# A change to a kernel

A Trainium2 kernel in raw Bass. Each change is traced through the code before it is run; then its result is given, and at the end why.

## The inputs

From the reference program:

~~~python
D_MODEL = 1024
BATCH = 1
SEQ = 512
DEPTH = 1
D_MIX = D_MODEL
D_MLSTM = D_MIX // 2
D_POOL = D_MIX - D_MLSTM
N_MLSTM_HEADS = 4
HEAD_DIM = D_MLSTM // N_MLSTM_HEADS
POOL_WINDOWS = (2, 4, 8, 16)
N_POOL_GROUPS = len(POOL_WINDOWS)
POOL_GROUP_DIM = D_POOL // N_POOL_GROUPS
N_DIRS = 2
N_GATE_COLS = N_DIRS * 2 * N_MLSTM_HEADS
D_IN_PROJ = 4 * D_MLSTM + N_GATE_COLS + D_POOL
D_FF = 4 * D_MODEL
CHUNK = 128
EPS = 1e-6
SSD_EXPAND = 2
D_INNER = SSD_EXPAND * D_MODEL
SSD_HEAD_DIM = 64
SSD_HEADS = D_INNER // SSD_HEAD_DIM
SSD_GROUPS = 4
SSD_HEADS_PER_GROUP = SSD_HEADS // SSD_GROUPS
SSD_STATE = 128
SSD_CONV = 4
SSD_CHUNK = 128
SSD_CONV_DIM = D_INNER + 2 * SSD_GROUPS * SSD_STATE
MLA_HEADS = 16
MLA_Q_LORA = 256
MLA_KV_LORA = 128
MLA_NOPE = 64
MLA_ROPE = 32
MLA_QK_DIM = MLA_NOPE + MLA_ROPE
MLA_V_DIM = 64
MLA_WIDTH = MLA_HEADS * MLA_V_DIM
ROPE_THETA = 10000.0
ATTN_Q_BLOCK = 128
D_FF_2 = 2816
FFN_CONV = 3
NORM_EPS = 1e-6
OFF_Z = D_INNER
def setup_inputs(seed=0):
    out = dict(first_inputs(seed))
    for name, value in second_inputs(seed + 1).items():
        if name != "x":
            out[name + "_2"] = value
    return out
def setup_inputs(seed=0):
    import zlib
    import numpy as np
    out = dict(_drawn_inputs(seed))
    spreads = {}
    factors = {'b_igate': 8.0,
     'g_head': 4.433,
     'norm_mix_g_2': 3.298,
     'conv_ssd_b_2': 4.123,
     'ssd_norm_g_2': 19.63,
     'q_a_norm_g_2': 8.0,
     'kv_a_norm_g_2': 8.0,
     'q_norm_g_2': 8.0,
     'k_norm_g_2': 8.0,
     'gate_b_2': 8.0,
     'norm_ffn_g_2': 11.54,
     'conv_ffn_b_2': 12.9,
     'd_skip_2': 42.096}
    for name, (base, spread) in spreads.items():
        noise = np.random.default_rng([zlib.crc32(name.encode()), seed]).standard_normal(out[name].shape)
        drawn = base * np.exp(spread * noise) if base else spread * noise
        out[name] = __import__('jax').numpy.asarray(drawn.astype(out[name].dtype))
    for name, factor in factors.items():
        out[name] = (out[name] * factor).astype(out[name].dtype)
    return out
~~~

## The kernel

This version passes the check below. Parts that the changes do not touch are left out, as marked.

~~~python
import numpy as np
import concourse.bass as bass
import concourse.mybir as mybir
P = 128
S = 512
D = 1024
KT = D // P
TOK = S // P
EPS = 1e-6
H1, DH = 4, 128
G1 = 36
WINDOWS = (2, 4, 8, 16)
SSD_H, SSD_P, SSD_G, XS_T, BC_T, TAPS = 32, 64, 4, 16, 8, 4
QH, QK, NOPE, ROPE, VD = 16, 96, 64, 32, 64
HU = 8
UP_T, TAPS_F = 22, 3
PAD = 8
SLAB = 16 * P
SLOTS = 3
PHASES = [("u", 2), ("q", 2), ("k", 2), ("v", 2), ("o", 2), ("out", 4), ("ff1a", 8), ("ff2a", 8), ("ff1b", 8),
# ... lines 21 to 31 stand in the diff
SLAB0, SLABS, FREED, PLACE, _freed, _freed_wide = {}, {}, {}, [], 0, 2
for _name, _whole, _first, _n in PLAN:
    SLAB0[_name], SLABS[_name] = len(PLACE), _n
    PLACE += range(STORED[_whole] + _first, STORED[_whole] + _first + _n)
    if _name in WIDE:
        FREED[_name], _freed_wide = _freed_wide, _freed_wide + _n
# ... lines 38 to 43 stand in the diff
                  ("a_log", 1), ("d_skip", 16), ("ssd_g", 16), ("qa_g", 2), ("kva_g", 1),
                  ("gate_b", 16), ("g_ffn2", 8), ("convf_w", 132), ("convf_b", 44)]:
    COLS[_name] = N_COLS
    N_COLS += _n
SH1, SC1, GT1, SH2, SC2, GT2 = (8 * n for n in range(6))
def build(nc, x_d, slabs_d, ada_d, cols_d, gate_w_d, pool_w_d, consts_d, inv_d, rope_d, qkg_d, out_d):
    f32, f32r, bf16 = mybir.dt.float32, mybir.dt.float32r, mybir.dt.bfloat16
    ALU, ACT, AX = mybir.AluOpType, mybir.ActivationFunctionType, mybir.AxisListType
    base = (nc.sbuf_base + 31) // 32 * 32
    K = 1024
    def at(name, shape, dt, offset):
        return nc.alloc_sbuf_tensor_at(name, [P] + shape, dt, offset=base + offset)
    x = at("x", [KT, S], f32, 0)
    raw = at("raw", [SLOTS, SLAB], f32, 16 * K)
    w_lo = at("w_lo", [SLOTS, SLAB], f32r, 16 * K)
    w_hi = at("w_hi", [SLOTS, SLAB], f32r, 40 * K)
    h = at("h", [2 * KT, S], f32r, 64 * K)
    h_hi, h_lo = h[:, 0:KT, :], h[:, KT:, :]
    A = 96 * K
    Z = A + 106 * K
    cols = at("cols", [N_COLS], f32, Z)
    consts = at("consts", [4, P], f32, Z + 1920)
    ident, keep_up, keep_low, causal = (consts[:, n, :] for n in range(4))
# ... lines 67 to 71 left out
    small = at("small", [16], f32, Z + 4224)
    eps, c_act = small[:, 0:1], small[:, 8:16]
# ... lines 74 to 76 left out
    kr_col = at("kr_col", [TOK, ROPE], f32, Z + 5312)
# ... lines 78 to 143 left out
    ys_hi = at("ys_hi", [XS_T, S], f32r, 64 * K)
    ys_lo = at("ys_lo", [XS_T, S], f32r, A)
    mix = at("mix", [8, S], f32, A + 32 * K)
    gm = at("gm", [8, S], f32, A + 88 * K)
# ... lines 148 to 164 stand in the diff
    rs_x_col, rs_col = small[:, 8:8 + TOK], small[:, 12:12 + TOK]
    spill_x = nc.dram_tensor("spill_x", (P, KT, S), f32, kind="Internal").ap()
    p3 = [at(f"p3_{n}", [1280], f32, place) for n, place in enumerate((80 * K, A + 48 * K))]
    pt = [at(f"pt_{n}", [1280], f32, (85, 90)[n] * K) for n in range(2)]
    mx = at("mx", [2, 3, TOK], f32, 95 * K + 768)
    att = at("att", [QH, S], f32r, A + 56 * K)
# ... lines 171 to 178 left out
    banks = [nc.alloc_psum_tensor(f"bank{n}", [P, S], f32) for n in range(8)]
    sems = {}
    def sem(name):
        if name not in sems:
            sems[name] = nc.alloc_semaphore(name)
        return sems[name]
    def col(name, n=0, first=0, rows=P):
        return cols[first:first + rows, bass.ds(COLS[name] + n, 1)]
    class Steps:
        def __init__(self, eng, name):
            self.eng, self.sem, self.n = eng, sem(name), 0
        def __call__(self, ins):
            self.n += 1
            ins.then_inc(self.sem, 1)
            self.eng.wait_ge(self.sem, self.n)
        def tell(self, ins, name, value):
            ins.then_inc(sem(name), 1)
            self.eng.wait_ge(sem(name), value)
# ... lines 197 to 212 left out
    def diagonals(a, back):
        first, wide = (P, a[:, 2 * P:]) if back else (7 * P, a[:, 0:8 * P])
        wide = wide.rearrange("p (r c) -> p r c", r=2)
# ... lines 216 to 222 left out
    def group_square(pair):
        return xbc[:, XS_T + (SSD_G if pair % 4 else 0) + pair // 4, :]
    def score_place(j):
        return ((1, 0), (2, 0), (6, 0), (2, 384))[j]
# ... lines 227 to 232 stand in the diff
        def _(sp):
            sp.dma_start(cols[:], cols_d).then_inc(sem("cols_in"), 16)
            for k in range(0, KT, 4):
                sp.dma_start(x[:, k:k + 4, :], x_d[:, k:k + 4, :]).then_inc(sem("x_in"), 16)
            sp.dma_start(consts[:], consts_d).then_inc(sem("consts_in"), 16)
            sp.dma_start(gw[:], gate_w_d).then_inc(sem("gate_w_in"), 16)
            for n in range(N_SLABS):
                if n == 1:
                    sp.wait_ge(sem("ada_in6"), 16)
                if n == 3:
                    sp.wait_ge(sem("gates_done"), 1)
                    sp.dma_start(pool_w[:], pool_w_d).then_inc(sem("pool_w_in"), 16)
                if n == SLAB0["out"] + 1:
                    sp.wait_ge(sem("ada_used"), 3 * KT)
                    for k in range(0, KT, 4):
                        sp.dma_start(x[:, k:k + 4, :], x_d[:, k:k + 4, :]).then_inc(sem("x_in"), 16)
                if n == SLAB0["xbc"] + 1:
                    sp.wait_ge(sem("bank_free_wide"), FREED["ff2b"] + KT)
# ... lines 251 to 262 stand in the diff
            sp.wait_ge(sem("out_sent"), 16 * KT)
        @block.scalar
        def _(act):
            do = Steps(act, "act_step")
            n_sq, n_root = 0, 0
            def fn(out, in_, f, **kw):
                return act.activation(out, in_, f, **kw)
            def tile_ready(name, t):
                act.wait_ge(sem("tile_done"), 2 * SLAB0[name] + t + 1)
            def free(ins, name, t):
                do.tell(ins, "bank_free", FREED[name] + t + 1)
            def weight_head(n):
# ... lines 275 to 281 stand in the diff
                    if n_sq >= 2:
                        act.wait_ge(sem("sq_used"), n_sq - 1)
                    n_sq += 1
                    do.tell(fn(buf[:, (n_sq - 1) % 2, :], tile, ACT.Square), "sq_ready", n_sq)
# ... lines 286 to 443 left out
            act.wait_ge(sem("bank_free"), FREED["misc"] + 2)
# ... lines 445 to 486 left out
            def half_tanh(pair):
                act.wait_ge(sem("tile_done"), 2 * SLAB0["z"] + pair + 1)
# ... lines 489 to 491 left out
            def exponentials(hd):
# ... lines 493 to 496 left out
                for nth, (j, lo, hi, used) in enumerate(paired(0)):
                    if hd >= 4:
                        act.wait_ge(sem("pv2_done"), TOK * (hd // 2 - 2) + nth + 1)
# ... lines 500 to 526 left out
            for t in range(16):
                tile_ready("gates", t)
                if t >= 12:
                    act.wait_ge(sem("ys_split"), 4 * (t - 11))
                free(fn(mix[:, t, :] if t < 8 else gm[:, t - 8, :], banks[t % 2][:], ACT.Sigmoid, bias=col("gate_b", t)),
                     "gates", t)
                if t % 2:
# ... lines 534 to 572 stand in the diff
                    else:
# ... lines 574 to 593 stand in the diff
                    hd = step
                    if hd >= 2:
                        act.wait_ge(sem("p3_turned"), hd - 1)
                    for i, lo, hi, used in spans(1):
                        act.wait_ge(sem("max_made"), TOK * hd + i + 1)
                        do.tell(fn(p3[hd % 2][:, used:used + hi], banks[i][:, 0:hi], ACT.Exp,
                                   scale=q_scale[:, TOK * (hd // HU) + i, hd % HU:hd % HU + 1],
                                   bias=mx[:, hd % 2, 1, i:i + 1], accum_out=mx[:, hd % 2, 2, i:i + 1]),
                                "p3_made", TOK * hd + i + 1)
                if step:
                    hd = step - 1
                    place = pt[hd % 2]
                    act.wait_ge(sem("p3_turned"), hd + 1)
                    if hd >= 2:
                        act.wait_ge(sem("pv3_done"), hd // 2)
# ... lines 609 to 614 stand in the diff
                if n >= 4:
                    for m in (2 * n - 8, 2 * n - 7):
                        unscaled_head(4, m, u4_hi, col("g_ffn2", m), ("bank_free", FREED["wo"]))
# ... lines 618 to 621 left out
            act.wait_ge(sem("bank_free"), FREED["upa"] + 2)
            for name, pairs, down, rest in (("upa", range(16), "downa", 8), ("upb", range(16, UP_T), "downb", 2)):
                for pair in pairs:
                    if pair:
                        weight_head(SLAB0[name] + pair - pairs[0] + 2)
                        for m in range(2):
# ... lines 628 to 631 left out
                            free(fn(facc[:, m, :], up_banks[pair][m][:], ACT.Identity, scale=col("convf_w", TAPS_F * tile + TAPS_F - 1),
                                    bias=col("convf_b", tile)), name, t)
# ... lines 634 to 638 left out
        def _(dve):
            do = Steps(dve, "dve_step")
            n_root = 0
            def free(ins, name, t, which="bank_free"):
# ... lines 643 to 649 stand in the diff
                return dve.tensor_tensor(lo, src, hi.bitcast(f32), ALU.subtract)
            def inverse_root(buf):
# ... lines 652 to 658 left out
            def add_to_x(name, gate=None, wide=False, total=0, between=None, weighted=None, unscaled=None):
                for m in range(KT):
# ... lines 661 to 663 left out
                    dve.wait_ge(sem("tile_done"), 2 * s + (2 if wide else m % 2 + 1))
                    bank = banks[(2 if wide else 0) + m % 2]
# ... lines 666 to 903 left out
                    dve.wait_ge(sem("bank_free"), FREED[up] + t + 1)
# ... lines 905 to 913 left out
                dve.wait_ge(sem("tile_done"), 2 * SLAB0[name] + 2)
# ... lines 915 to 919 left out
            dve.wait_ge(sem("bank_free"), FREED["misc"] + 4)
# ... lines 921 to 950 left out
            for n in range(XS_T + BC_T):
                dve.wait_ge(sem("bank_free"), FREED["xbc"] + n + 1)
# ... lines 953 to 974 left out
            def gated_pair(pair):
                y = xbc[:, pair, :]
                dve.wait_ge(sem("pv2_done"), TOK * (pair + 1))
# ... lines 978 to 985 left out
            def masked_scores(g):
                for j, lo, hi, used in sorted(paired(0), key=lambda block_row: block_row[0] != 2):
                    bank, first = score_place(j)
# ... lines 989 to 1020 left out
            for g in range(SSD_G):
                dve.wait_ge(sem("group_root"), g + 1)
                do(dve.reciprocal(rs_g[:, g, :], rs_g[:, g, :]))
                for k in range(4 * g, 4 * g + 4):
                    do(dve.scalar_tensor_tensor(zt[:], xbc[:, k, :], col("ssd_g", k), rs_g[:, g, :], ALU.mult, ALU.mult))
                    do.tell(split(ys_hi[:, k, :], ys_lo[:, k, :], zt[:]), "ys_split", k + 1)
# ... lines 1027 to 1033 stand in the diff
            half = ROPE // 2
            cos, sin = rope[:, 0, :, :], rope[:, 1, :, :]
            def gains(keys):
                return (qk_g[:, keys, first:first + half].unsqueeze(1).to_broadcast([P, TOK, half]) for first in (NOPE, NOPE + half))
# ... lines 1038 to 1040 left out
            for keys, table in ((1, k_rope), (0, q_rope)):
# ... lines 1042 to 1046 left out
                if keys:
                    dve.wait_ge(sem("gain_turned"), 1)
                    squared = q_rope[:, 0, :, :]
                    do(dve.tensor_tensor(squared, kr_col[:], kr_col[:], ALU.mult))
                    do(dve.tensor_reduce(k_sum, squared, AX.X, ALU.add))
                    do(dve.tensor_tensor(table[:, 0, :, :], table[:, 0, :, :], kr_col[:], ALU.mult))
# ... lines 1053 to 1118 stand in the diff
                    top, bias = (mx[:, hd % 2, n, i:i + 1] for n in range(2))
                    do(dve.tensor_reduce(top, banks[i][:, 0:hi], AX.X, ALU.max))
                    do.tell(dve.tensor_scalar(bias, top, q_scale[:, TOK * (hd // HU) + i, hd % HU:hd % HU + 1], -1.0,
                                              ALU.mult, ALU.mult), "max_made", TOK * hd + i + 1)
            maxima(0)
            for step in range(QH + 2):
                if step < QH:
                    hd = step
                    for half in range(2):
                        totals = mx[:, hd % 2, 2, 2 * half:2 * half + 2]
                        dve.wait_ge(sem("p3_made"), TOK * hd + 2 * half + 2)
# ... lines 1130 to 1132 left out
                    dve.wait_ge(sem("pv3_done"), pair + 1)
                    do.tell(dve.tensor_copy(ao[:], banks[7][:]), "pair_taken", pair + 1)
                if step + 1 < QH:
# ... lines 1136 to 1141 stand in the diff
                do(dve.tensor_tensor(mix[:, m, :], mix[:, m, :], mt[:], ALU.add))
# ... lines 1143 to 1148 stand in the diff
            modulated(4, lambda k: col("g_ffn2", k), slab=SLAB0["upa"])
            first_tiles("upa", [fpad[:, m, TAPS_F - 1:TAPS_F - 1 + S] for m in range(2)])
            for up, pairs in (("upa", range(16)), ("upb", range(16, UP_T))):
                for pair in pairs:
                    place = pair - pairs[0]
                    if pair:
                        weight_tail(SLAB0[up] + place + 2)
                    for m in range(2):
                        dve.wait_ge(sem("bank_free"), FREED[up] + 2 * place + m + 1)
# ... lines 1158 to 1174 left out
            for m in range(KT):
                dve.wait_ge(sem("tile_done"), 2 * SLAB0["downb"] + m + 1)
# ... lines 1177 to 1181 left out
        def _(pool):
# ... lines 1183 to 1188 left out
            for g, size in enumerate(WINDOWS):
                pool.wait_ge(sem("bank_free"), FREED["u"] + g + 1)
# ... lines 1191 to 1204 left out
            for hd in range(QH):
                for i, lo, hi, used in spans(1):
# ... lines 1207 to 1209 left out
                    pool.tensor_scalar(part, part, total, 1.0, ALU.mult, ALU.mult).then_inc(sem("p3_scaled"), 1)
        @block.tensor
        def _(pe):
            n_sq = 0
            def three(out, w, a, start, stop):
                pe.matmul(out, w[0], a[0], start=start, stop=False)
                pe.matmul(out, w[0], a[1], start=False, stop=False)
                return pe.matmul(out, w[1], a[0], start=False, stop=stop)
            def weights(slab, tile, n=1):
                part = slice(P * tile, P * (tile + n))
                return w_hi[:, slab % SLOTS, part], w_lo[:, slab % SLOTS, part]
            def product(name, hi, lo, kt=KT, slabs=None, stage=None, between=None, made=None):
                wide = name in WIDE
                bank0, which = (2, "bank_free_wide") if wide else (0, "bank_free")
                for n in range(SLABS[name]) if slabs is None else slabs:
                    slab = SLAB0[name] + n
                    if n == 1 and between is not None:
                        between()
                    pe.wait_ge(sem("w_split"), slab + 1)
                    if n == 0 and stage is not None:
                        if FREED[name]:
                            pe.wait_ge(sem("bank_free"), FREED[name])
                        for k in range(KT):
                            pe.wait_ge(sem("h_ready"), KT * (stage - 1) + k + 1)
                            for m in range(2):
                                last = three(banks[m][:], weights(slab, KT * m + k), (hi[:, k, :], lo[:, k, :]), k == 0,
                                             k == KT - 1)
                                if k == KT - 1:
                                    last.then_inc(sem("tile_done"), 1)
                        continue
                    for m in range(1 if wide else 2):
                        t = n if wide else 2 * n + m
                        if FREED[name] + t > 1:
                            pe.wait_ge(sem(which), FREED[name] + t - 1)
                        for k in range(kt):
                            if t == 0 and made is not None:
                                pe.wait_ge(sem(made[0]), made[1] + k + 1)
                            last = three(banks[bank0 + t % 2][:], weights(slab, (16 if wide else KT) * m + k),
                                         (hi[:, k, :], lo[:, k, :]), k == 0, k == kt - 1)
                        last.then_inc(sem("tile_done"), 2 if wide else 1)
# ... lines 1250 to 1260 left out
            def spread(column, name):
                for t in range(TOK):
                    last = pe.matmul(root_bank[:, P * t:P * t + P], column[:, t:t + 1].to_broadcast([P, P]), ident, start=True, stop=True)
                last.then_inc(sem(name), 1)
# ... lines 1265 to 1269 left out
                pe.wait_ge(sem("w_split"), slab + 1)
# ... lines 1271 to 1278 left out
                last.then_inc(sem("tile_done"), 2)
                pe.wait_ge(sem("w_split"), slab + 2)
                pe.wait_ge(sem("bank_free"), FREED[name])
# ... lines 1282 to 1286 left out
                            last.then_inc(sem("tile_done"), 1)
# ... lines 1288 to 1309 left out
                pe.wait_ge(sem("w_split"), slab + 1)
                pe.wait_ge(sem("bank_free"), FREED[name] + t - 1)
                for k in range(KT):
                    last = three(banks[m][:], weights(slab, KT * m + k), (h_hi[:, k, :], h_lo[:, k, :]), k == 0, k == KT - 1)
                last.then_inc(sem("tile_done"), 1)
            def value_tile(name, m):
                slab = SLAB0[name]
                pe.wait_ge(sem("w_split"), slab + 1)
                pe.wait_ge(sem("bank_free"), FREED[name] + m - 1)
# ... lines 1319 to 1323 left out
                last.then_inc(sem("tile_done"), 1)
# ... lines 1325 to 1334 left out
            pe.wait_ge(sem("w_split"), 1)
# ... lines 1336 to 1343 left out
                        last.then_inc(sem("tile_done"), 1)
# ... lines 1345 to 1385 left out
            pe.wait_ge(sem("bank_free"), FREED["v_0"] + 2)
# ... lines 1387 to 1399 left out
                        pe.wait_ge(sem("bank_free"), FREED["k_1"] + 2)
# ... lines 1401 to 1421 left out
                pe.wait_ge(sem("w_split"), slab + 1)
# ... lines 1423 to 1427 left out
                    pe.wait_ge(sem("bank_free"), FREED["out"])
# ... lines 1429 to 1434 left out
                                last.then_inc(sem("tile_done"), 1)
# ... lines 1436 to 1441 left out
                    pe.wait_ge(sem("bank_free"), FREED["out"] + 2 * n + m - 1)
# ... lines 1443 to 1445 left out
                    last.then_inc(sem("tile_done"), 1)
# ... lines 1447 to 1493 left out
            def group_scores(g):
                pe.wait_ge(sem("xbc_ready"), XS_T + SSD_G + g + 1)
                for j, lo, hi, used in sorted(spans(0), key=lambda block_row: block_row[0] != 2):
                    if g == 0 and j == 0:
                        pe.wait_ge(sem("bank_free"), FREED["xbc"] + XS_T + BC_T)
# ... lines 1499 to 1502 left out
                    bank, first = score_place(j)
# ... lines 1504 to 1507 left out
            def z_tile(pair):
                slab, m = SLAB0["z"] + pair // 2, pair % 2
                pe.wait_ge(sem("w_split"), slab + 1)
                if pair:
                    pe.wait_ge(sem("bank_free"), FREED["z"] + pair)
                for k in range(KT):
                    last = three(banks[0][:], weights(slab, KT * m + k), (h3_hi[:, k, :], h3_lo[:, k, :]), k == 0, k == KT - 1)
                last.then_inc(sem("tile_done"), 1)
            def pair_values(pair):
# ... lines 1517 to 1520 left out
                for nth, (j, lo, hi, used) in enumerate(paired(0)):
# ... lines 1522 to 1526 left out
                    last.then_inc(sem("pv2_done"), 1)
# ... lines 1528 to 1548 left out
                group_means([SSD_G - 1])
            group_means(range(SSD_G - 1))
            pe.wait_ge(sem("bank_free"), FREED["gates"])
# ... lines 1552 to 1592 stand in the diff
            pe.wait_ge(sem("heads_ready"), 16)
            def scores(hd):
                for i, lo, hi, used in spans(1):
                    if hd:
                        pe.wait_ge(sem("p3_made"), TOK * (hd - 1) + i + 1)
# ... lines 1598 to 1600 left out
            def turn_probabilities(hd):
                if hd:
                    pe.wait_ge(sem("pt_made"), hd)
                for i, lo, hi, used in spans(1):
                    pe.wait_ge(sem("p3_scaled"), TOK * hd + i + 1)
                    for j in range(i + 1):
                        bank, first = ((4, 0), (5, 0), (6, 0), (5, 384))[j]
# ... lines 1608 to 1621 left out
            for step in range(QH + 2):
                if step < QH:
                    scores(step)
                if step >= 3 and step % 2:
# ... lines 1626 to 1632 stand in the diff
                total_square(3)
            product_from_unscaled("upa", (u4_hi, u4_lo), (h_hi, h_lo), 4, third_total)
            pe.wait_ge(sem("root_copied"), 2)
            for t in range(4, 2 * SLABS["upa"]):
                slab, m = SLAB0["upa"] + t // 2, t % 2
                pe.wait_ge(sem("w_split"), slab + 1)
                if t >= 6:
                    pe.wait_ge(sem("bank_free"), FREED["upa"] + t - 5)
                for k in range(KT):
                    last = three(up_banks[t // 2][m][:], weights(slab, KT * m + k), (h_hi[:, k, :], h_lo[:, k, :]), k == 0, k == KT - 1)
                last.then_inc(sem("tile_done"), 1)
# ... lines 1644 to 1646 left out
def kernel(**inputs):
# ... lines 1648 to 1674 left out
    uq = np.zeros((2, P, SLAB), w_in.dtype)
    uq[:, :, 0:1536] = one["w_uq_2"].reshape(2, P, 2, 768).transpose(2, 1, 0, 3).reshape(2, P, 1536)
    ukv = np.zeros((2, P, SLAB), w_in.dtype)
# ... lines 1678 to 1701 left out
               "g_final": tiles(f["g_final"]), "g_mix2": tiles(one["norm_mix_g_2"]),
# ... lines 1703 to 1710 left out
    at = np.arange(P)
# ... lines 1712 to 1730 left out
~~~

## The check

Each version is built for the chip and then run in the instruction-level simulator with its race detector on. The run must end, and the outputs must be finite and agree with the reference within bounds. A version can fail by a data race, a semaphore race, a deadlock, NaN or inf, wrong values, a read of memory that it has not written, or a refusal by the build. The simulator fills memory that was never written with NaN and refuses most reads of bytes that still belong to an earlier tile.

## Change 1, to the kernel above

~~~diff
--- before.py
+++ after.py
@@ -21,11 +21,17 @@
           ("ff2b", 8), ("misc", 2), ("xbc", 12), ("z", 8), ("gates", 8), ("ssd", 8), ("ukv", 2), ("uq", 2),
           ("mla", 4), ("wo", 4), ("upa", 16), ("downa", 8), ("upb", 6), ("downb", 4)]
 PLAN = [("q_0", "q", 0, 1), ("k_0", "k", 0, 1), ("v_0", "v", 0, 1), ("q_1", "q", 1, 1), ("k_1", "k", 1, 1), ("v_1", "v", 1, 1),
-        ("u", "u", 0, 2), ("o", "o", 0, 2)] + [(_name, _name, 0, _n) for _name, _n in PHASES[5:]]
+        ("u", "u", 0, 2), ("o", "o", 0, 2)]
+for _name, _n in PHASES[5:]:
+    if _name == "ssd":
+        PLAN += [("ssd_a", "ssd", 0, 2), ("uq_0", "uq", 0, 1), ("ssd_b", "ssd", 2, 2), ("uq_1", "uq", 1, 1), ("ssd_c", "ssd", 4, 4),
+                 ("ukv", "ukv", 0, 1)]
+    elif _name not in ("ukv", "uq"):
+        PLAN.append((_name, _name, 0, _n))
 BESIDE = [[("q_1", 1)], [("k_1", 0), ("k_1", 1)], [("v_1", 0)], [("v_1", 1)],
           [("u", 0), ("u", 1)], [("u", 2), ("u", 3)], [("o", 0), ("o", 1)], [("o", 2), ("o", 3)]]
-WIDE = ("ff2a", "ff2b", "ssd", "downa")
-OWN_BANKS = ("uq", "ukv")
+WIDE = ("ff2a", "ff2b", "ssd_a", "ssd_b", "ssd_c", "downa")
+OWN_BANKS = ("uq_0", "uq_1", "ukv")
 STORED, _stored = {}, 0
 for _name, _n in PHASES:
     STORED[_name], _stored = _stored, _stored + _n
@@ -38,6 +44,8 @@
     elif _name not in OWN_BANKS:
         FREED[_name], _freed = _freed, _freed + 2 * _n
 N_SLABS = len(PLACE)
+SSD_AT = [SLAB0[_name] + _n for _name in ("ssd_a", "ssd_b", "ssd_c") for _n in range(SLABS[_name])]
+UQ_AT, UKV_AT, UQ_COLS = (SLAB0["uq_0"], SLAB0["uq_1"]), SLAB0["ukv"], 1536
 COLS, N_COLS = {}, 0
 for _name, _n in [("c", 8), ("b_ada", 48), ("g_mix", 8), ("gate_bias", 1), ("g_head", 4), ("pool_scale", 4),
                   ("g_ffn", 8), ("g_final", 8), ("g_mix2", 8), ("conv_w", 96), ("conv_b", 24), ("dt_bias", 1),
@@ -148,17 +156,17 @@
     q2 = at("q2", [QH, S], f32, A + 56 * K)
     k2 = at("k2", [QH, S], f32, A)
     v2 = at("v2", [TOK, QH * VD], f32, 64 * K)
-    qn_hi = at("qn_hi", [3, S], f32r, A + 76 * K)
-    qn_lo = at("qn_lo", [3, S], f32r, A + 82 * K)
+    qn_hi = at("qn_hi", [3, S], f32r, 0)
+    qn_lo = at("qn_lo", [3, S], f32r, 6 * K)
     tt = [at(f"tt_{n}", [HU, QK], f32, place) for n, place in enumerate((A + 48 * K, A + 51 * K, 80 * K))]
-    tsq = at("tsq", [2, HU, QK], f32, 83 * K)
+    tsq = [at(f"tsq_{n}", [HU, QK], f32, place) for n, place in enumerate((12 * K, 83 * K))]
     turned = at("turned", [HU, ROPE], f32, A + 54 * K)
     q_rope = at("q_rope", [2, TOK, ROPE], f32, A + 55 * K)
     k_rope = at("k_rope", [2, TOK, ROPE], f32, A + 54 * K)
-    stat = at("stat", [2, 3, HU], f32, 95 * K + 512)
-    q_sum = at("q_sum", [2 * TOK, HU], f32, 92 * K)
-    q_root = at("q_root", [2 * TOK, HU], f32, 92 * K + 256)
-    q_scale = at("q_scale", [2 * TOK, HU], f32, 95 * K)
+    q_sum = at("q_sum", [2 * TOK, HU], f32, 15 * K)
+    q_root = at("q_root", [2 * TOK, HU], f32, 15 * K + 256)
+    q_scale = at("q_scale", [2 * TOK, HU], f32, 15 * K + 512)
+    stat = at("stat", [2, 3, HU], f32, 15 * K + 768)
     k_sum = small[:, 4:8]
     nope_gain = gain[0:QK, 0:1]
     eps_squared = small[:, 4:5]
@@ -227,6 +235,16 @@
     first_banks, root_bank = [banks[n] for n in (4, 5)], banks[6]
     up_banks = [(first_banks, banks[0:2], banks[6:8])[n % 3] for n in range(SLABS["upa"])] + [banks[0:2]] * SLABS["upb"]
     near_banks, far_banks = [banks[n] for n in (5, 7)], [banks[n] for n in (3, 4)]
+    unit_banks = [(banks[0], banks[1]), (banks[4], banks[5])]
+    def turned_banks(n):
+        return banks[6:8] if n < 8 or n % 2 == 0 else banks[2:4]
+    def unit_product(eng, n):
+        if n % 4 == 3 and n != 11:
+            eng.wait_ge(sem("tile_done"), 2 * (UQ_AT + (UKV_AT,))[min(n // 4, 2)] + 2)
+        else:
+            eng.wait_ge(sem("unit_done"), n + 1 - (n > 3) - (n > 7))
+    def width(n):
+        return UQ_COLS if n in UQ_AT else SLAB
     block = nc.Block()
     with block:
         @block.sync
@@ -251,12 +269,18 @@
                     sp.dma_start(spill_x, x[:]).then_inc(sem("x_spilled"), 16)
                 if n >= SLOTS:
                     sp.wait_ge(sem("tile_done"), 2 * (n - SLOTS) + 2)
-                if n in (SLAB0["gates"] + 4, SLAB0["gates"] + 5):
-                    sp.wait_ge(sem("pv2_done"), TOK * XS_T)
+                if n == SLAB0["mla"] + 3:
+                    sp.wait_ge(sem("p3_made"), TOK * QH)
                     sp.wait_ge(sem("x_spilled"), 16)
-                    part = slice(4 * (n - SLAB0["gates"] - 4), 4 * (n - SLAB0["gates"] - 3))
-                    sp.dma_start(x[:, part, :], spill_x[:, part, :]).then_inc(sem("x_back"), 16)
-                sp.dma_start(raw[:, n % SLOTS, :], slabs_d[PLACE[n], :, :]).then_inc(sem(f"raw_in{n % SLOTS}"), 16)
+                    for k in range(0, KT, 4):
+                        sp.dma_start(x[:, k:k + 4, :], spill_x[:, k:k + 4, :]).then_inc(sem("x_back"), 16)
+                if n == UKV_AT:
+                    sp.dma_start(raw[:, n % SLOTS, :].rearrange("p (c e) -> p c e", c=2),
+                                 slabs_d[PLACE[n]:PLACE[n] + 2, :, 0:SLAB // 2].rearrange("c p e -> p c e"))\
+                      .then_inc(sem(f"raw_in{n % SLOTS}"), 16)
+                else:
+                    sp.dma_start(raw[:, n % SLOTS, 0:width(n)], slabs_d[PLACE[n], :, 0:width(n)])\
+                      .then_inc(sem(f"raw_in{n % SLOTS}"), 16)
             for m in range(KT):
                 sp.wait_ge(sem("x_final"), m + 1)
                 sp.dma_start(out_d[:, m, :], x[:, m, :]).then_inc(sem("out_sent"), 16)
@@ -275,7 +299,7 @@
                 act.wait_ge(sem(f"raw_in{n % SLOTS}"), 16 * (n // SLOTS) + 16)
                 if n >= SLOTS:
                     act.wait_ge(sem("tile_done"), 2 * (n - SLOTS) + 2)
-                do.tell(fn(w_hi[:, n % SLOTS, :], raw[:, n % SLOTS, :], ACT.Copy), "w_head", n + 1)
+                do.tell(fn(w_hi[:, n % SLOTS, 0:width(n)], raw[:, n % SLOTS, 0:width(n)], ACT.Copy), "w_head", n + 1)
             def squares(tiles, buf):
                 nonlocal n_sq
                 for tile in tiles:
@@ -534,39 +558,36 @@
                     weight_head(SLAB0["gates"] + t // 2 + 2)
             act.dma_start(rope[:], rope_d).then_inc(sem("rope_in"), 16)
             act.dma_start(qk_g[:], qkg_d).then_inc(sem("rope_in"), 16)
-            for n in range(8):
-                if n == 2:
-                    act.wait_ge(sem("gain_turned"), 1)
-                    do.tell(fn(nope_gain[0:NOPE, :], banks[5][0:NOPE, 0:1], ACT.Copy), "gain_ready", 1)
-                weight_head(SLAB0["ssd"] + n + 2)
-            def unit_in(n):
-                queries, c, tok = n // 8, n // 4 % 2, n % 4
-                if n % 2:
-                    act.wait_ge(sem("tile_done"), 2 * (SLAB0["ukv"] + n // 4) + n % 4 // 2 + 1)
-                else:
-                    act.wait_ge(sem("unit_done"), n // 2 + 1)
-                first, second = banks[2 * (n % 2)], banks[2 * (n % 2) + 1]
-                nope = first[:].rearrange("p (h e) -> p h e", h=HU)
+            weight_head(SSD_AT[1] + 1)
+            act.wait_ge(sem("gain_turned"), 1)
+            do.tell(fn(nope_gain[0:NOPE, :], banks[5][0:NOPE, 0:1], ACT.Copy), "gain_ready", 1)
+            weight_head(SSD_AT[1] + 2)
+            def by_head(bank, columns):
+                return bank[:, 0:HU * columns].rearrange("p (h e) -> p h e", h=HU)
+            def query_in(n):
+                unit_product(act, n)
+                first, second = unit_banks[n % 2]
                 if n >= 2:
-                    act.wait_ge(sem("unit_summed"), n - 1)
-                if queries:
-                    act.wait_ge(sem("heads_turned"), n - 2)
-                    do.tell(fn(tt[n % 3][:, :, 0:NOPE], nope, ACT.Copy), "unit_taken", n + 1)
-                    do(fn(tsq[:, n % 2, :, 0:NOPE], nope, ACT.Square))
-                    do.tell(fn(tsq[:, n % 2, :, NOPE:QK], second[:, 0:HU * ROPE].rearrange("p (h e) -> p h e", h=HU), ACT.Square),
-                            "unit_squared", n + 1)
-                else:
-                    do.tell(fn(tsq[:, n % 2, :, 0:NOPE], nope, ACT.Square), "unit_squared", n + 1)
-                    do.tell(fn(v2[:, tok, S * c:S * c + S], second[:], ACT.Copy), "unit_taken", n + 1)
-                if n % 4 == 3:
-                    weight_head(SLAB0["ukv"] + n // 4 + 2)
+                    act.wait_ge(sem("heads_turned"), n - 1)
+                do.tell(fn(tt[n % 2][:, :, 0:NOPE], by_head(first, NOPE), ACT.Copy), "unit_taken", n + 1)
+                if n:
+                    act.wait_ge(sem("unit_summed"), n)
+                do(fn(tsq[0][:, :, 0:NOPE], by_head(first, NOPE), ACT.Square))
+                do.tell(fn(tsq[0][:, :, NOPE:QK], by_head(second, ROPE), ACT.Square), "unit_squared", n + 1)
+            def key_squares(n):
+                unit_product(act, n)
+                act.wait_ge(sem("unit_summed"), 8 if n < 10 else n - 1)
+                do.tell(fn(tsq[n % 2][:, :, 0:NOPE], by_head(unit_banks[n % 2][0], NOPE), ACT.Square), "unit_squared", n + 1)
+            def value_in(n):
+                c, tok = n // 4 - 2, n % 4
+                do.tell(fn(v2[:, tok, S * c:S * c + S], unit_banks[n % 2][1][:], ACT.Copy), "unit_taken", n + 1)
             def unit_out(n):
-                queries, c, tok = n // 8, n // 4 % 2, n % 4
+                queries, c, tok = n < 8, n // 4 % 2, n % 4
                 act.wait_ge(sem("heads_turned"), n + 1)
                 for half in range(2):
                     h0 = 8 * c + 4 * half
                     ins = fn((q2 if queries else k2)[0:QK, h0:h0 + 4, P * tok:P * tok + P],
-                             banks[4 + 2 * (n % 2) + half][0:QK, :].rearrange("p (h t) -> p h t", h=4), ACT.Copy,
+                             turned_banks(n)[half][0:QK, :].rearrange("p (h t) -> p h t", h=4), ACT.Copy,
                              scale=nope_gain if queries else 1.0)
                     if half:
                         do.tell(ins, "heads_ready", n + 1)
@@ -574,20 +595,40 @@
                         do(ins)
             def unit_root(n):
                 act.wait_ge(sem("unit_summed"), n + 1)
-                do.tell(fn(stat[:, n % 2, 1, :], stat[:, n % 2, 0, :], ACT.Sqrt, scale=1.0 / QK, bias=eps), "unit_root", n + 1)
-            act.wait_ge(sem("mix_made"), 8)
-            unit_in(0)
-            unit_root(0)
-            unit_in(1)
-            for n in range(16):
-                if n:
+                do.tell(fn(stat[:, n % 2, 1, :], stat[:, n % 2, 0, :], ACT.Sqrt, scale=1.0 / QK, bias=eps), "unit_root", n - 7)
+            for first, slab in ((0, SSD_AT[3]), (4, SSD_AT[5])):
+                query_in(first)
+                query_in(first + 1)
+                unit_out(first)
+                weight_head(slab)
+                query_in(first + 2)
+                unit_out(first + 1)
+                query_in(first + 3)
+                unit_out(first + 2)
+                weight_head(slab + 1)
+                unit_out(first + 3)
+                if first:
+                    act.wait_ge(sem("unit_summed"), 8)
+                    do.tell(fn(q_root[:], q_sum[:], ACT.Sqrt, scale=1.0 / QK, bias=eps), "q_root", 1)
+                weight_head(slab + 2)
+            weight_head(UKV_AT)
+            weight_head(SLAB0["mla"])
+            key_squares(8)
+            unit_root(8)
+            act.wait_ge(sem("tile_done"), 2 * SSD_AT[7] + 2)
+            value_in(8)
+            key_squares(9)
+            value_in(9)
+            for n in range(8, 16):
+                if n > 8:
                     unit_out(n - 1)
-                if n + 1 < 8:
+                if n + 1 < 16:
                     unit_root(n + 1)
                 if n + 2 < 16:
-                    unit_in(n + 2)
-            act.wait_ge(sem("unit_summed"), 16)
-            do.tell(fn(q_root[:], q_sum[:], ACT.Sqrt, scale=1.0 / QK, bias=eps), "q_root", 1)
+                    key_squares(n + 2)
+                    value_in(n + 2)
+                if n == 14:
+                    do(fn(small[:, 3:4], small[:, 0:1], ACT.Exp))
             unit_out(15)
             for step in range(QH + 1):
                 if step < QH:
@@ -609,6 +650,7 @@
                     do(fn(place[:, 0:S], banks[4][:], ACT.Copy))
                     do(fn(place[:, S:2 * S], banks[5][:], ACT.Copy))
                     do.tell(fn(place[:, 2 * S:], banks[6][:, 0:256], ACT.Copy), "pt_made", hd + 1)
+            weight_head(SLAB0["mla"] + 1)
             do(fn(small[:, 3:4], small[:, 0:1], ACT.Sqrt))
             for n in range(8):
                 weight_head(SLAB0["mla"] + n + 2)
@@ -643,7 +685,8 @@
                 do.tell(ins, which, FREED[name] + t + 1)
             def weight_tail(n):
                 dve.wait_ge(sem("w_head"), n + 1)
-                do.tell(dve.tensor_tensor(w_lo[:, n % SLOTS, :], raw[:, n % SLOTS, :], w_hi[:, n % SLOTS, :].bitcast(f32),
+                part = slice(0, width(n))
+                do.tell(dve.tensor_tensor(w_lo[:, n % SLOTS, part], raw[:, n % SLOTS, part], w_hi[:, n % SLOTS, part].bitcast(f32),
                                           ALU.subtract), "w_split", n + 1)
             def split(hi, lo, src):
                 do(dve.tensor_copy(hi, src))
@@ -1027,7 +1070,6 @@
                 weight_tail(SLAB0["gates"] + g + 2)
             for n in range(SSD_G, 8):
                 weight_tail(SLAB0["gates"] + n + 2)
-            dve.wait_ge(sem("bank_free"), FREED["gates"] + 16)
             for k in (2, 0, 1):
                 do.tell(split(qn_hi[:, k, :], qn_lo[:, k, :], qa[:, k, :]), "qn_made", 1 + (k + 1) % 3)
             dve.wait_ge(sem("rope_in"), 32)
@@ -1053,66 +1095,67 @@
                     do(dve.tensor_tensor(table[:, 1, :, 0:half], table[:, 1, :, 0:half], kr_col[:, :, half:], ALU.mult))
                     do(dve.tensor_tensor(table[:, 1, :, half:], table[:, 1, :, half:], kr_col[:, :, 0:half], ALU.mult))
                     do(dve.tensor_tensor(kr_col[:], table[:, 0, :, :], table[:, 1, :, :], ALU.add))
-            for m in range(8):
-                dve.wait_ge(sem("tile_done"), 2 * (SLAB0["ssd"] + m) + 2)
+            def mixed_ssd(m):
+                dve.wait_ge(sem("tile_done"), 2 * SSD_AT[m] + 2)
                 do.tell(dve.tensor_tensor(mix[:, m, :], mix[:, m, :], banks[2 + m % 2][:], ALU.mult), "bank_free_wide",
-                        FREED["ssd"] + m + 1)
-                do.tell(dve.tensor_copy(small[:, 2:3], small[:, 0:1]), "mix_made", m + 1)
-                weight_tail(SLAB0["ssd"] + m + 2)
-                if m == 5:
-                    dve.wait_ge(sem("x_back"), 32)
-                    dve.wait_ge(sem("x_root_spread"), 1)
-                if m in (5, 6):
-                    for k in range(4 * m - 20, 4 * m - 16):
-                        ins = dve.scalar_tensor_tensor(x[:, k, :], x[:, k, :], col("g_final", k), root_bank[:], ALU.mult, ALU.mult)
-                        if k < KT - 1:
-                            do(ins)
-                        else:
-                            do.tell(ins, "x_scaled", 1)
+                        FREED["ssd_a"] + m + 1)
             def unit_sums(n):
-                queries, c, tok = n // 8, n // 4 % 2, n % 4
+                tok = n % 4
                 dve.wait_ge(sem("unit_squared"), n + 1)
-                if queries:
-                    do.tell(dve.tensor_reduce(q_sum[:, TOK * c + tok, :], tsq[:, n % 2, :, :], AX.X, ALU.add), "unit_summed", n + 1)
+                if n < 8:
+                    do.tell(dve.tensor_reduce(q_sum[:, n, :], tsq[0][:], AX.X, ALU.add), "unit_summed", n + 1)
                 else:
-                    do(dve.tensor_reduce(stat[:, n % 2, 0, :], tsq[:, n % 2, :, 0:NOPE], AX.X, ALU.add))
+                    do(dve.tensor_reduce(stat[:, n % 2, 0, :], tsq[n % 2][:, :, 0:NOPE], AX.X, ALU.add))
                     do.tell(dve.tensor_scalar(stat[:, n % 2, 0, :], stat[:, n % 2, 0, :], k_sum[:, tok:tok + 1], None, ALU.add),
                             "unit_summed", n + 1)
             def keys_scaled(n):
-                tok, scale = n % 4, stat[:, n % 2, 2, :]
-                dve.wait_ge(sem("unit_root"), n + 1)
+                tok, scale, place = n % 4, stat[:, n % 2, 2, :], tt[(n - 8) % 3]
+                dve.wait_ge(sem("unit_root"), n - 7)
                 do(dve.reciprocal(scale, stat[:, n % 2, 1, :]))
-                if n >= 3:
-                    dve.wait_ge(sem("heads_turned"), n - 2)
-                do(dve.tensor_tensor(tt[n % 3][:, :, 0:NOPE], banks[2 * (n % 2)][:].rearrange("p (h e) -> p h e", h=HU),
+                dve.wait_ge(sem("heads_turned"), 8 if n < 11 else n - 2)
+                do(dve.tensor_tensor(place[:, :, 0:NOPE], unit_banks[n % 2][0][:].rearrange("p (h e) -> p h e", h=HU),
                                      scale.unsqueeze(2).to_broadcast([P, HU, NOPE]), ALU.mult))
-                do.tell(dve.tensor_tensor(tt[n % 3][:, :, NOPE:QK], kr_col[:, tok, :].unsqueeze(1).to_broadcast([P, HU, ROPE]),
+                do.tell(dve.tensor_tensor(place[:, :, NOPE:QK], kr_col[:, tok, :].unsqueeze(1).to_broadcast([P, HU, ROPE]),
                                           scale.unsqueeze(2).to_broadcast([P, HU, ROPE]), ALU.mult), "heads_scaled", n + 1)
             def queries_roped(n):
                 tok = n % 4
-                dve.wait_ge(sem("tile_done" if n % 2 else "unit_done"),
-                            2 * (SLAB0["ukv"] + n // 4) + n % 4 // 2 + 1 if n % 2 else n // 2 + 1)
-                dve.wait_ge(sem("heads_turned"), n - 2)
-                raw_rope = banks[2 * (n % 2) + 1][:, 0:HU * ROPE].rearrange("p (h e) -> p h e", h=HU)
-                place = tt[n % 3][:, :, NOPE:QK]
+                unit_product(dve, n)
+                if n >= 2:
+                    dve.wait_ge(sem("heads_turned"), n - 1)
+                raw_rope = unit_banks[n % 2][1][:, 0:HU * ROPE].rearrange("p (h e) -> p h e", h=HU)
+                place = tt[n % 2][:, :, NOPE:QK]
                 along, across = (q_rope[:, s, tok, :].unsqueeze(1).to_broadcast([P, HU, ROPE]) for s in range(2))
                 do(dve.tensor_tensor(place, raw_rope, along, ALU.mult))
                 do(dve.tensor_tensor(turned[:, :, 0:half], raw_rope[:, :, half:], across[:, :, 0:half], ALU.mult))
                 do(dve.tensor_tensor(turned[:, :, half:], raw_rope[:, :, 0:half], across[:, :, half:], ALU.mult))
                 do.tell(dve.tensor_tensor(place, place, turned[:], ALU.add), "heads_scaled", n + 1)
-            unit_sums(0)
-            for n in range(16):
-                if n < 8:
-                    keys_scaled(n)
-                else:
+            mixed_ssd(0)
+            weight_tail(SSD_AT[1] + 1)
+            weight_tail(SSD_AT[1] + 2)
+            mixed_ssd(1)
+            for first, slab in ((0, SSD_AT[3]), (4, SSD_AT[5])):
+                for n in range(first, first + 4):
                     queries_roped(n)
+                    unit_sums(n)
+                    if n == first + 1:
+                        weight_tail(slab)
+                mixed_ssd(2 + first // 2)
+                weight_tail(slab + 1)
+                weight_tail(slab + 2)
+                mixed_ssd(3 + first // 2)
+            dve.wait_ge(sem("q_root"), 1)
+            do(dve.reciprocal(q_root[:], q_root[:]))
+            do(dve.tensor_scalar(q_scale[:], q_root[:], QK ** -0.5, None, ALU.mult))
+            weight_tail(UKV_AT)
+            mixed_ssd(6)
+            weight_tail(SLAB0["mla"])
+            unit_sums(8)
+            for n in range(8, 16):
+                keys_scaled(n)
+                if n == 8:
+                    mixed_ssd(7)
                 if n + 1 < 16:
                     unit_sums(n + 1)
-                if n % 4 == 2:
-                    weight_tail(SLAB0["ukv"] + n // 4 + 2)
-            dve.wait_ge(sem("q_root"), 1)
-            do(dve.reciprocal(q_root[:], q_root[:]))
-            do.tell(dve.tensor_scalar(q_scale[:], q_root[:], QK ** -0.5, None, ALU.mult), "q_scaled", 1)
             def maxima(hd):
                 for i, lo, hi, used in spans(1):
                     dve.wait_ge(sem("s3_done"), TOK * hd + i + 1)
@@ -1136,6 +1179,7 @@
                     maxima(step + 1)
                 if pair is not None:
                     do.tell(split(att[:, 2 * pair, :], att[:, 2 * pair + 1, :], ao[:]), "att_made", pair + 1)
+            weight_tail(SLAB0["mla"] + 1)
             for m in range(8):
                 dve.wait_ge(sem("tile_done"), 2 * SLAB0["mla"] + m + 1)
                 free(dve.tensor_tensor(mt[:], gm[:, m, :], banks[m % 2][:], ALU.mult), "mla", m)
@@ -1143,6 +1187,12 @@
                 do.tell(split(mm_hi[:, m, :], mm_lo[:, m, :], mix[:, m, :]), "mm_made", m + 1)
                 if m % 2:
                     weight_tail(SLAB0["mla"] + m // 2 + 2)
+                if m == 4:
+                    dve.wait_ge(sem("x_back"), 32)
+                    dve.wait_ge(sem("x_root_spread"), 1)
+                if m in (4, 5, 6, 7):
+                    for k in range(2 * m - 8, 2 * m - 6):
+                        do(dve.scalar_tensor_tensor(x[:, k, :], x[:, k, :], col("g_final", k), root_bank[:], ALU.mult, ALU.mult))
             do.tell(dve.memset(mean[:], 1.0 / D), "mean_set", 2)
             do(dve.memset(fpad[:], 0.0))
             add_to_x("wo", total=3, unscaled=(4, u4_hi, u4_lo, lambda m: col("g_ffn2", m)))
@@ -1552,41 +1602,67 @@
             product("gates", h3_hi, h3_lo, between=last_means)
             def gain_turn():
                 pe.wait_ge(sem("gain_made"), 1)
-                pe.transpose(banks[5][0:QK, 0:P], q_rope[:, 0, 0:QK // ROPE, :].rearrange("p a e -> p (a e)"), ident)                  .then_inc(sem("gain_turned"), 1)
-                spread(rs_x_col, "x_root_spread")
-            product("ssd", ys_hi, ys_lo, 16, between=gain_turn, made=("ys_split", 0))
-            pe.wait_ge(sem("bank_free"), FREED["gates"] + 16)
-            pe.wait_ge(sem("bank_free_wide"), FREED["ssd"] + 8)
-            pe.wait_ge(sem("x_scaled"), 1)
+                pe.transpose(banks[5][0:QK, 0:P], q_rope[:, 0, 0:QK // ROPE, :].rearrange("p a e -> p (a e)"), ident)\
+                  .then_inc(sem("gain_turned"), 1)
             def unit(n):
-                queries, tok, slot = n // 8, slice(P * (n % 4), P * (n % 4) + P), (SLAB0["ukv"] + n // 4) % SLOTS
-                pe.wait_ge(sem("w_split"), SLAB0["ukv"] + n // 4 + 1)
+                queries, tok, c = n < 8, slice(P * (n % 4), P * (n % 4) + P), n // 4 % 2
+                slab = UQ_AT[c] if queries else UKV_AT
+                slot = slab % SLOTS
+                pe.wait_ge(sem("w_split"), slab + 1)
                 pe.wait_ge(sem("qn_made"), 3 if queries else 1)
-                if n >= 2:
+                if n == 0:
+                    pe.wait_ge(sem("bank_free"), FREED["gates"] + 16)
+                elif n == 1:
+                    pe.wait_ge(sem("gain_ready"), 1)
+                else:
                     pe.wait_ge(sem("unit_squared"), n - 1)
                     pe.wait_ge(sem("unit_taken"), n - 1)
                     pe.wait_ge(sem("heads_scaled"), n - 1)
                 kt, wide = (2, QK) if queries else (1, NOPE + VD)
                 def columns(w, k, lo, hi):
-                    return w[:, slot, HU * wide * k:HU * wide * (k + 1)].rearrange("p (h e) -> p h e", h=HU)[:, :, lo:hi]
+                    at_k = k if queries else c
+                    return w[:, slot, HU * wide * at_k:HU * wide * (at_k + 1)].rearrange("p (h e) -> p h e", h=HU)[:, :, lo:hi]
                 for half, (lo, hi) in enumerate(((0, NOPE), (NOPE, wide))):
                     for k in range(kt):
                         kk = k if queries else 2
-                        last = three(banks[2 * (n % 2) + half][:, 0:HU * (hi - lo)], (qn_hi[:, kk, tok], qn_lo[:, kk, tok]),
+                        last = three(unit_banks[n % 2][half][:, 0:HU * (hi - lo)], (qn_hi[:, kk, tok], qn_lo[:, kk, tok]),
                                      (columns(w_hi, k, lo, hi), columns(w_lo, k, lo, hi)), k == 0, k == kt - 1)
-                last.then_inc(sem("tile_done" if n % 2 else "unit_done"), 1)
+                if n % 4 == 3 and n != 11:
+                    last.then_inc(sem("tile_done"), 2)
+                else:
+                    last.then_inc(sem("unit_done"), 1)
             def turn_heads(n):
                 pe.wait_ge(sem("heads_scaled"), n + 1)
-                pe.wait_ge(sem("unit_taken"), n + 1)
-                if n >= 2:
-                    pe.wait_ge(sem("heads_ready"), n - 1)
+                if n < 8:
+                    pe.wait_ge(sem("unit_taken"), n + 1)
+                if n == 9:
+                    pe.wait_ge(sem("bank_free_wide"), FREED["ssd_a"] + 8)
+                elif n:
+                    pe.wait_ge(sem("heads_ready"), n if n < 9 else n - 1)
                 for hh in range(HU):
-                    last = pe.transpose(banks[4 + 2 * (n % 2) + hh // 4][0:QK, P * (hh % 4):P * (hh % 4) + P],
-                                        tt[n % 3][:, hh, :], ident)
+                    last = pe.transpose(turned_banks(n)[hh // 4][0:QK, P * (hh % 4):P * (hh % 4) + P],
+                                        tt[n % 2 if n < 8 else (n - 8) % 3][:, hh, :], ident)
                 last.then_inc(sem("heads_turned"), 1)
-            for n in range(2):
-                unit(n)
-            for n in range(16):
+            for t in range(8):
+                pe.wait_ge(sem("w_split"), SSD_AT[t] + 1)
+                pe.wait_ge(sem("bank_free_wide"), FREED["ssd_a"] + t - 1)
+                if t == 1:
+                    gain_turn()
+                for k in range(16):
+                    if t == 0:
+                        pe.wait_ge(sem("ys_split"), k + 1)
+                    last = three(banks[2 + t % 2][:], weights(SSD_AT[t], k), (ys_hi[:, k, :], ys_lo[:, k, :]), k == 0, k == 15)
+                    if k == 15:
+                        last.then_inc(sem("tile_done"), 2)
+                    if t in (2, 4) and k % 3 == 0 and k < 15:
+                        n = 2 * (t - 2) + k // 3
+                        if k < 12:
+                            unit(n)
+                        if k:
+                            turn_heads(n - 1)
+                    if t == 7 and k in (10, 13):
+                        unit(8 + k // 13)
+            for n in range(8, 16):
                 if n + 2 < 16:
                     unit(n + 2)
                 turn_heads(n)
@@ -1626,7 +1702,9 @@
                     weighted_values((step - 3) // 2)
                 if 1 <= step <= QH:
                     turn_probabilities(step - 1)
-            product("mla", att[:, 0:16:2, :], att[:, 1:16:2, :], made=("att_made", 0))
+            def spread_x_root():
+                spread(rs_x_col, "x_root_spread")
+            product("mla", att[:, 0:16:2, :], att[:, 1:16:2, :], between=spread_x_root, made=("att_made", 0))
             product("wo", mm_hi, mm_lo, made=("mm_made", 0))
             def third_total():
                 pe.wait_ge(sem("mean_set"), 2)
~~~

### Trace

1. The diff, hunk by hunk.
- PLAN: `ssd` becomes `ssd_a`, `ssd_b` and `ssd_c` (2, 2, 4 slabs), with `uq_0` and `uq_1` between them and one `ukv` slab last. WIDE and OWN_BANKS follow.
- New `SSD_AT`, `UQ_AT`, `UKV_AT`.
- `qn_hi`, `qn_lo`, `tsq_0`, `q_sum`, `q_root`, `q_scale` and `stat` move into bytes 0 to 16K, over `x`.
- Helpers `unit_banks`, `turned_banks`, `unit_product`, `width`.
- SP: x restore moves from gates+4/+5 to mla+3; narrow loads for uq; one joined load for ukv.
- ACT, DVE, PE: query units run inside ssd tiles t=2 and t=4, key units after. Semaphores `mix_made`, `x_scaled` and `q_scaled` lose their increments.
- DVE loses its `bank_free` gates+16 wait. x scaling and the `x_root_spread` matmuls move into the mla phase.

2. Slab numbers. With s = SLAB0["ssd_a"]: ssd tiles use s, s+1, s+3, s+4, s+6..s+9; uq uses s+2 and s+5; ukv is s+10, mla is s+11. `_freed_wide` adds 2+2+4, so `FREED["ssd_a"] + m + 1` runs through 8 and meets `downa` as before. The other two families sit in OWN_BANKS and add nothing. The counts agree.

3. Does `tile_done` still rise in slab order? At t=2, `unit(3)` is issued at k=9 and adds 2 for s+2; k=15 then adds 2 for s+3. At t=4, unit 7 does the same for s+5 before s+6. Unit 15 closes s+10. The Trainium skill's TensorE page says matmuls start and complete in program order, so each threshold names its slab.

4. `unit_done` values: incrementers are units 0,1,2,4,5,6,8..14. Unit 4 waits 5-1=4, unit 8 waits 9-2=7, unit 11 waits 10, unit 14 waits 13. Each equals the count at its own increment. Unit 15 waits `2 * UKV_AT + 2`, from `min(15 // 4, 2)`. No off-by-one.

5. Deadlock at the start? Gates heads and tails reach gates+9 = s+1, so PE does t=0, then passes w_split s+2 at t=1 and runs `gain_turn`. That releases DVE's rope code (`gain_turned`) and ACT's gain copy. ACT heads s+2 and s+3; DVE tails both before `mixed_ssd(1)`. PE t=2 needs w_split s+4, which is the tail of s+3, and `bank_free_wide` +1 from `mixed_ssd(0)`. It proceeds.

6. Units in t=2. Unit 1 waits `gain_ready`, which protects bank 5. `turn_heads(0)` waits heads_scaled 1 and unit_taken 1. ACT: query_in(0), query_in(1) (needs unit_summed 1), unit_out(0), head s+4 (load needs tile_done of s+1), query_in(2). PE unit 2 needs squared, taken and scaled 1; unit 3 needs 2; `turn_heads(3)` at k=12 needs heads_ready 3, and ACT's `unit_out(2)` precedes the head of s+5. Head s+6 needs tile_done of s+3, the end of t=2, which nothing on ACT holds back. DVE tails s+4 after unit 1, then `mixed_ssd(2)`, s+5, s+6, `mixed_ssd(3)`. No cycle.

7. Units 4..7 in t=4 repeat this. Head s+7 needs tile s+4, s+8 needs unit 7, s+9 needs the end of t=4. DVE's `q_root` wait comes after its tail of s+9; ACT issues `q_root` before that head, so both go on. Tail s+10, `mixed_ssd(6)` (t=6, w_split s+9) and tail s+11 (load needs s+8) follow. PE t=7 needs w_split s+10 and `FREED + 6`; unit 8 needs w_split s+11. All are present.

8. Key units. Unit 8 at k=10 and unit 9 at k=13 of t=7 wait values 7 and 8 of three semaphores. DVE: sums(8), keys_scaled(8) on unit_root 1, `mixed_ssd(7)`, sums(9). ACT: key_squares(8), unit_root(8), wait for t=7, value_in(8), key_squares(9). `turn_heads(9)` writes banks 2 and 3 after `FREED["ssd_a"] + 8`; n=10 waits heads_ready 9. The last trip, n=15, waits heads_ready 14, the reader of n=13 in banks 2 and 3.

9. SBUF overlap with live `ys_hi` (64K..96K) and `ys_lo` (A..A+32K). `v2`, `tsq_1` at 83K and `k2` at A are all written by ACT after `2 * SSD_AT[7] + 2`. `tt[2]` at 80K is first written at keys_scaled(10), after DVE's `mixed_ssd(7)`. `tt[0]`, `tt[1]` and `turned` lie at A+48K..A+55K, past `mix`. Queries use these, `tsq_0` and `q2` at A+56K. `turned` shares bytes with `k_rope`, whose last use precedes the weight tails on DVE. Closed by order.

10. New x-region tenants: qn 0..12K, `tsq_0` 12K..15K, then 256+256+256+192 bytes, ending at 15K+960. Are the old tenants and the spill finished? The old restore into the same bytes waited `pv2_done` 64 and `x_spilled`; DVE's gated pairs wait `pv2_done` through pair 15. Ordering after the spill DMA rests on SSD writers in unprinted lines; the old pv2 wait fits such writers existing.

11. Removed gates+16 wait: `mixed_ssd(0)` reads `mix` written by ACT. PE's gates tile 15 waited for 14 frees before ssd t=0, covering `mix` tiles 0..7. The rope tables wait `rope_in` 32, whose DMAs ACT issues after all gates frees. PE unit 0 waits gates+16 itself.

12. Buffer reuse. `query_in(n)` waits heads_turned n-1 for `tt[n%2]` and unit_summed n for `tsq[0]`. Keys: n=11 waits heads_turned 9 for `tt[0]`; n=10 waits unit_summed 9. `stat` row 0 for n is rewritten after unit_root of n-1. ACT and DVE may read a query's second bank together, a collision by the PSUM page; the earlier text has the same unordered pair of reads and passed this check.

13. Slab contents. uq is 2*768=1536 columns, as loaded. ukv joins two stored slabs' first 1024 columns; `at_k = c` picks 1024*c, matching HU*(64+64). The destination keeps partitions in dim 0.

14. x restore: mla+3 waits p3_made 64 (q_scale's last reader) and `tile_done` of mla slab 0. DVE needs it at m=4, after only slabs 0 to 2, so no cycle. The spread into bank 6 follows att_made 8; its readers finish before `mean_set` 2, which guards the next total. `rs_x_col` staying intact so long rests on unprinted lines. `q_scaled` has no printed waiter; `max_made` orders q_scale for ACT.

15. Weighing: no printed line gives a fault. The riskiest access is `v2` and `tsq_1` over `ys_hi` while ssd tiles still read it, closed by `act.wait_ge(sem("tile_done"), 2 * SSD_AT[7] + 2)`. The residual risk lies in hidden waits and the hidden spill ordering. The forecast is a pass.

Verdict before the run: it passes the check (chance of passing: 80 in 100).

### Result

The version failed with a data race.

~~~text
PsumBankConflict: PSUM bank conflict (core 0): Activation READ(bank1) and the earlier DVE READ(bank1) both use PSUM bank 1, partitions 0-31, and nothing orders them: the earlier instruction is DVE instruction #806 and engine Activation is only synchronized with DVE instructions through #802.
Prior Instruction I-5463 : DVE TensorTensor wait:S[dve_step]>=344 out=[dt.float32@turned_166_set+16:[[256, 128], [32, 8], [1, 16]]] in=[dt.float32@bank1_set:[[512, 128], [32, 8], [1, 16]], dt.float32@q_rope_167_set+144:[[256, 128], [0, 8], [1, 16]]] op=AluOpType.mult  update:S[dve_step]++1
Current Instruction I-2337 : ACT Activation wait:S[act_step]>=246 out=[dt.float32@tsq_0_164_set+64:[[768, 128], [96, 8], [1, 32]]] in=[dt.float32@bank1_set:[[512, 128], [1, 256]], 0, 1, 0] func=ActivationFunctionType.Square  update:S[unit_squared]++1
~~~

## Trying a fix

Step 12 named this pair: DVE #806 (`turned`) and ACT's Square into `tsq_0` read bank1. Its excuse fails: formerly `unit_sums(n)`, waiting `unit_squared`, preceded `queries_roped(n)`; the query loop reversed them. ACT is synchronized only through #802. Restoring that order supplies the missing edge for all eight units.

~~~diff
--- before.py
+++ after.py
@@ -1136,6 +1136,6 @@
             for first, slab in ((0, SSD_AT[3]), (4, SSD_AT[5])):
                 for n in range(first, first + 4):
+                    unit_sums(n)
                     queries_roped(n)
-                    unit_sums(n)
                     if n == first + 1:
                         weight_tail(slab)
~~~

DVE now waits `unit_squared` n+1 before it reads the second bank, so ACT's read of it has ended, in banks 1 and 5 alike. Besides PE's product of unit n, `query_in(n)` needs only `heads_turned` n-1 and `unit_summed` n, which come from earlier units, so no cycle appears. No count or address changes. Key units are already ordered through `unit_root`. The remaining risk is a second fault in left-out lines, such as the lifetime of `rs_x_col` or the x spill; a pass is likelier. Chance of passing: 84 in 100.

The patched version passed the check.

The run confirms that waiting for `unit_squared` before `queries_roped` cures the fault and that the new order makes no cycle; the patched version was not run on a chip. DVE gives up roping a query unit beside ACT's squares, and its roping now also follows the sum. ACT could instead wait for `heads_scaled` at n + 1 before its last `Square`, with the failing version's DVE order kept; that version was not run.

## Why change 1 failed

The rule comes from the Trainium skill's PSUM page: two engines may not use one bank and quadrant at once, two reads included. Before the change, the wait at the head of `unit_sums` kept these reads apart, since ACT raises `unit_squared` on its last read of the pair.

A chip would be harmed if the reads overlap: the page reports error 1004 and wrong data for a ScalarE read against a VectorE read on one bank and quadrant.

The trace in hindsight. Step 12 went wrong. It named the exact pair, "ACT and DVE may read a query's second bank together, a collision by the PSUM page", then dismissed it with "the earlier text has the same unordered pair of reads and passed this check". The old `queries_roped` has no such wait inside it, but its caller does: in the old loop the kept line `unit_sums(n + 1)` stands in each trip but the last, ahead of the next trip's roping.

Step 15's "no printed line gives a fault" fell with it. Step 6 ran through the units and, apart from the guard on bank 5, checked only for a cycle, never which engine reads bank 1 when.

To carry over. When a change reorders calls on one engine, such as a sum moved behind a bank read, list the semaphore waits inside each moved call and check whether one of them kept two engines' accesses, reads or writes, to one PSUM bank and quadrant apart.
